# A change to a kernel

A Trainium2 kernel in raw Bass. Each change is traced through the code before it is run; then its result is given, and at the end why.

## The inputs

From the reference program:

~~~python
D_MODEL = 2048
BATCH = 1
SEQ = 512
DEPTH = 1
PLE_DIM = 256
D_CONV = D_MODEL // 2
CONV_K = 3
D_REC = D_MODEL // 2
HG_HEAD_DIM = 128
HG_HEADS = D_REC // HG_HEAD_DIM
HG_VDIM = D_REC // HG_HEADS
CHUNK = 64
EPS = 1e-6
LB_FLOOR = 1e-30
IN_SPLITS = [D_CONV, D_CONV, D_CONV, D_CONV,
             D_REC, D_REC, D_REC, D_REC,
             D_MODEL, D_MODEL]
IN_COLS = sum(IN_SPLITS)
ATTN_WIDTH = D_MODEL // 2
HEAD_DIM_ATTN = 128
N_HEADS_ATTN = ATTN_WIDTH // HEAD_DIM_ATTN
DILATION_PATTERNS = ((128, 1), (512, 4), (2048, 16))
RET_WIDTH = D_MODEL // 2
N_HEADS_RET = 4
RET_V_DIM = RET_WIDTH // N_HEADS_RET
RET_QK_DIM = RET_V_DIM // 2
RET_CHUNK = 128
MIX_WIDTH = ATTN_WIDTH + RET_WIDTH
IN_SPLIT_SIZES = (ATTN_WIDTH, ATTN_WIDTH, ATTN_WIDTH, ATTN_WIDTH,
                  N_HEADS_RET * RET_QK_DIM, N_HEADS_RET * RET_QK_DIM, RET_WIDTH, RET_WIDTH)
IN_PROJ_WIDTH = sum(IN_SPLIT_SIZES)
NORM_EPS = 1e-6
MASK_VALUE = -1e30
_drawn_inputs = setup_inputs
def setup_inputs(seed=0):
    out = dict(first_inputs(seed))
    for name, value in second_inputs(seed + 1).items():
        if name != "x":
            out[name + "_2"] = value
    return out
def setup_inputs(seed=0):
    import zlib
    import numpy as np
    out = dict(_drawn_inputs(seed))
    spreads = {}
    factors = {'norm_mix_g': 3.964,
     'hg_norm_g': 8.0,
     'ple_norm_g': 8.0,
     'final_norm_g': 2.703,
     'norm_gain_2': 8.0,
     'b_ada_2': 3.572,
     'final_gain_2': 2.844}
    for name, (base, spread) in spreads.items():
        noise = np.random.default_rng([zlib.crc32(name.encode()), seed]).standard_normal(out[name].shape)
        drawn = base * np.exp(spread * noise) if base else spread * noise
        out[name] = __import__('jax').numpy.asarray(drawn.astype(out[name].dtype))
    for name, factor in factors.items():
        out[name] = (out[name] * factor).astype(out[name].dtype)
    return out
~~~

## The kernel

This version passes the check below. Parts that the changes do not touch are left out, as marked.

~~~python
from collections import deque
import numpy as np
import concourse.bass as bass
from concourse import mybir
F32 = mybir.dt.float32
F32R = mybir.dt.float32r
F16 = mybir.dt.float16
U16 = mybir.dt.uint16
ALU = mybir.AluOpType
ACT = mybir.ActivationFunctionType
S = 512
D = 2048
# ... lines 13 to 29 left out
class Signal:
    def __init__(self, nc, name, by=1):
        self.sem, self.by, self.n, self.at = nc.alloc_semaphore(name), by, 0, {}
    def step(self, *events):
        self.n += self.by
        for e in events:
            assert e not in self.at, e
            self.at[e] = self.n
        return self.by
class Engine:
    def __init__(self, e):
        self.e, self.met, self.table = e, {}, None
    def wait_ge(self, signal, value):
        if self.met.get(signal, 0) < value:
            self.e.wait_ge(signal.sem, value)
            self.met[signal] = value
# ... lines 46 to 49 left out
def write_out(programs):
    asked = {name: None for name in programs}
    moved = True
    while programs and moved:
        moved = False
        for name in list(programs):
            while True:
                q = asked[name]
                if q is not None and q[1] not in q[0].at:
                    break
                moved = True
                try:
                    asked[name] = programs[name].send(None if q is None else q[0].at[q[1]])
# ... lines 63 to 79 left out
def idle(n):
    for _ in range(n):
        yield
class Turns:
# ... lines 84 to 96 left out
    def rest(self, n):
        if self.specials:
            self.specials.appendleft(idle(n))
# ... lines 100 to 150 left out
HALF = [slice(0, 256), slice(256, 512)]
# ... lines 152 to 162 left out
def build(nc, xT, pT, vec, logits, cst, masks, ident, w_in, w_a, w_b, w_o, w_gate, w_proj,
# ... lines 164 to 166 left out
    T, A, V, G, Y = (Engine(e) for e in (nc.tensor, nc.scalar, nc.vector, nc.gpsimd, nc.sync))
    base = 16512
    def sb(name, shape, dt, at):
        return nc.alloc_sbuf_tensor_at(name, [128] + shape, dt, offset=base + at)
# ... lines 171 to 177 left out
    ONES = ONES_R[:, :].bitcast(F32)
# ... lines 179 to 181 left out
    VV = sb("V", [NVEC], F32, C0 + 3072)
# ... lines 183 to 185 left out
    W0 = C0 + 3680 + 4 * NVEC
# ... lines 187 to 193 left out
    bank = [nc.alloc_psum_tensor(f"bank{i}", [128, 512], F32) for i in range(8)]
    dense = Signal(nc, "dense_matmuls")
    side = Signal(nc, "side_matmuls")
# ... lines 197 to 213 left out
    banks = {}
    shared = [False]
    def take(n, low, high):
        got = [b for b in age if shared[0] or low <= b < high][:n]
        for b in got:
            age.remove(b)
            age.append(b)
        return got
    def special_bank(key, by, event):
        b = take(1, NDENSE, 8)[0]
        banks[key] = b
        was, held[b] = held[b], (by, event)
        return bank[b], was
# ... lines 227 to 229 left out
    def pe_dense(name, xh, xl, ready, swap=False, kmap=None, fed=False, cols=slice(0, 512)):
        nk = NK[name]
        mine = take(4, 0, NDENSE)
        banks[name] = mine
# ... lines 234 to 236 left out
        for k in range(nk):
# ... lines 238 to 245 left out
            for q, i, parts in work:
                kk = kmap[q] if kmap else q
                b = mine[i]
                c = slice(i * 128, i * 128 + 128)
# ... lines 250 to 255 left out
                for j in parts:
# ... lines 257 to 267 left out
                    ins = nc.tensor.matmul(bank[b][:, cols], l, r[:, cols], start=first, stop=final)
                    done = [(name, i)] * (j == 2 and q == nk - 1)
                    done += [("unit", n)] * (j == 2 and k % 2 == 1 and (q, i) == work[-1][:2])
                    if done:
                        ins.then_inc(dense.sem, dense.step(*done))
# ... lines 273 to 276 left out
    def act_dense(name, feed=None, ahead=2):
        for k in range(NK[name]):
            n = FIRST[name] + k // 2
            while made["hi"] < hi_upto(n, k):
                m = made["hi"]
                made["hi"] += 1
                if m == 0:
                    yield from feed.upto(1)
                    A.wait_ge(ld["w0"], (yield ld["w0"], 0))
                    nc.scalar.copy(WH[:, 0, 0], RAW[:, 0, 0]).then_inc(hi.sem, hi.step("first"))
                    A.wait_ge(raw[0], (yield raw[0], 0))
                    nc.scalar.copy(WH[:, 0, 1], RAW[:, 0, 1]).then_inc(hi.sem, hi.step(0))
# ... lines 289 to 292 left out
                nc.scalar.copy(WH[:, m % NSPL], RAW[:, m % NRAW]).then_inc(hi.sem, hi.step(m))
# ... lines 294 to 351 left out
    def ones_sum(out, src, event=None, start=True, stop=True):
        ins = nc.tensor.matmul(out[:, :], ONES, src, start=start, stop=stop)
        if event:
            ins.then_inc(side.sem, side.step(event))
# ... lines 356 to 400 left out
    EE = sb("EE", [2, 512], F32, W0 + 75808)
    XX = sb("XX", [3, 512], F32, W0 + 79904)
    EL = sb("EL", [512], F32R, W0 + 75808)
    EH = sb("EH", [512], F32R, W0 + 79904 + 4096)
    AT = sb("AT", [2560], F32, W0 + 86048)
    TMP = sb("TMP", [2, 512], F32, W0 + 94240)
    ATD = AT[:, :].rearrange("p (c x) -> p c x", x=640)[:, :, 0:128]
    CH = [slice(128 * c, 128 * c + 128) for c in range(4)]
# ... lines 409 to 481 left out
    def norm0_pe():
        b, was = special_bank("r0", dve, ("r0", "m"))
# ... lines 484 to 517 left out
    FU = [EE[:, 0], EE[:, 1], XX[:, 0], XX[:, 1]]
    def forget_act(half):
        c0 = 4 * half
        yield
        if not half:
            yield from idle(5)
# ... lines 524 to 531 left out
        if half:
            for i in range(4):
                A.wait_ge(ev_d, (yield ev_d, (("bg", 0), i)))
        else:
            A.wait_ge(pool, (yield pool, "pad"))
        for i in range(4):
            nc.scalar.activation(FT[i], LF[:, i], ACT.Abs).then_inc(act.sem, act.step(("f_abs", half, i)))
            if i % 2:
                yield
        A.use(LNEXP)
        for i in range(4):
            A.wait_ge(act, (yield act, ("f_abs", half, i)))
            nc.scalar.activation(FT[i], FT[i], ACT.Exp, scale=-1.0
                                 ).then_inc(act.sem, act.step(("f_exp", half, i)))
            if i % 2:
                yield
        A.use(LNEXP)
        for i in range(4):
            A.wait_ge(act, (yield act, ("f_exp", half, i)))
            nc.scalar.activation(FT[i], FT[i], ACT.Ln, bias=1.0).then_inc(act.sem, act.step(("f_ln", half, i)))
            if i % 2:
                yield
        A.wait_ge(dve, (yield dve, "lb_na8"))
        for i in range(4):
            A.wait_ge(dve, (yield dve, ("f_log", half, i)))
            nc.scalar.activation(FU[i], FT[i], ACT.Abs, bias=NA8[:, c0 + i:c0 + i + 1]
                                 ).then_inc(act.sem, act.step(("f_uabs", half, i)))
            if i % 2:
                yield
        A.use(LNEXP)
        for i in range(4):
            A.wait_ge(act, (yield act, ("f_uabs", half, i)))
            nc.scalar.activation(FU[i], FU[i], ACT.Exp, scale=-1.0
                                 ).then_inc(act.sem, act.step(("f_uexp", half, i)))
            if i % 2:
                yield
        A.use(LNEXP)
        for i in range(4):
            A.wait_ge(act, (yield act, ("f_uexp", half, i)))
            nc.scalar.activation(FU[i], FU[i], ACT.Ln, bias=1.0
                                 ).then_inc(act.sem, act.step(("f_uln", half, i)))
            if i % 2:
                yield
    def forget_dve(half):
        c0 = 4 * half
        if half:
            V.wait_ge(dve, (yield dve, ("o", 3)))
        else:
            V.wait_ge(dve, (yield dve, ("r0", "r")))
            V.wait_ge(xhi, (yield xhi, ("h", 3)))
            V.wait_ge(xlo, (yield xlo, ("h", 3)))
        for i in range(4):
            V.wait_ge(dense, (yield dense, (("fl", half), i)))
            src = bank[banks["fl", half][i]][:, :]
            if half:
                nc.vector.tensor_copy(LF[:, i], src).then_inc(ev_d.sem, ev_d.step((("fl", half), i)))
            else:
                nc.vector.tensor_tensor(LF[:, i], src, R0[:, :], ALU.mult
                                        ).then_inc(ev_d.sem, ev_d.step((("fl", half), i)))
        yield
        if not half:
            yield from idle(5)
        yield from idle(2)
        for i in range(4):
            V.wait_ge(act, (yield act, ("f_sig", half, i)))
            nc.vector.tensor_scalar(KK[:, i], KK[:, i], OML[:, c0 + i:c0 + i + 1], None, ALU.mult
                                    ).then_inc(dve.sem, dve.step(("kk", half, i)))
        yield from idle(6)
        for i in range(4):
            V.wait_ge(act, (yield act, ("f_ln", half, i)))
            nc.vector.scalar_tensor_tensor(out=FT[i], in0=LF[:, i], scalar=0.0, in1=FT[i], op0=ALU.min,
                                           op1=ALU.subtract).then_inc(dve.sem, dve.step(("f_ls", half, i)))
        V.wait_ge(act, (yield act, "lb_l1p"))
        for i in range(4):
            V.wait_ge(dve, (yield dve, ("f_ls", half, i)))
            nc.vector.tensor_scalar(FT[i], FT[i], L1P[:, c0 + i:c0 + i + 1], None, ALU.add
                                    ).then_inc(dve.sem, dve.step(("f_log", half, i)))
        yield from idle(6)
        for i in range(4):
            V.wait_ge(act, (yield act, ("f_uln", half, i)))
# ... lines 612 to 631 stand in the diff
                y = 32 * (n % 4)
# ... lines 633 to 684 stand in the diff
        T.wait_ge(was[0], (yield was))
        b2, was = special_bank(("hn", hh), dve, (("hn", hh), "m"))
        T.wait_ge(was[0], (yield was))
# ... lines 688 to 694 stand in the diff
            if c == 3:
                ins.then_inc(side.sem, side.step(("av", hh)))
        yield
        yield
        T.wait_ge(act, (yield act, ("osh", hh)))
        T.wait_ge(dve, (yield dve, ("osl", hh)))
        ones_sum2(b2, EH[:, :], EL[:, :], (("hn", hh), "sum"))
        yield
        yield
    def hgrn_act(i, hh):
        half = hh // 4
        lf, r = LF[:, i], RR[:, :]
        def take(lev):
            A.wait_ge(side, (yield side, ("prod", hh, lev)))
            b = bank[banks["prod", hh, lev]]
            if hh:
                A.wait_ge(side, (yield side, ("av", hh - 1)))
# ... lines 712 to 719 stand in the diff
                               ).then_inc(act.sem, act.step(("take", hh, 9)))
        for lev in range(1, 10):
            h = 1 << (lev - 1)
            E = EE[:, lev % 2]
            def vw(t):
                return t.rearrange("p (n x) -> p n x", x=2 * h)
            A.use(LNEXP)
            if lev == 1:
                A.wait_ge(dve, (yield dve, ("lf", half, i)))
            else:
                A.wait_ge(dve, (yield dve, ("b", hh, lev - 1)))
            if lev > 2:
                A.wait_ge(dve, (yield dve, ("xl", hh, lev - 2)))
            elif hh % 4 == 0:
                A.wait_ge(dve, (yield dve, ("lf", half, 3)))
            elif lev == 1:
                A.wait_ge(dve, (yield dve, (("hn", hh - 1), "r")))
            else:
                A.wait_ge(side, (yield side, (("hn", hh - 1), "sum")))
            nc.scalar.activation(vw(E)[:, :, h:], vw(lf)[:, :, h:], ACT.Exp
                                 ).then_inc(act.sem, act.step(("up", hh, lev)))
            if lev == 1:
                A.wait_ge(pool, (yield pool, ("r", hh)))
            else:
                A.wait_ge(dve, (yield dve, ("rr", hh, lev - 1)))
# ... lines 745 to 753 stand in the diff
                             ).then_inc(act.sem, act.step(("osq", hh)))
        A.wait_ge(act, (yield act, ("osq", hh)))
        nc.scalar.copy(EH[:, :], EE[:, 0]).then_inc(act.sem, act.step(("osh", hh)))
        yield
        yield
        yield
        yield from rsqrt_act(("hn", hh), XX[:, 0], XX[:, 1])
        yield
    def hgrn_dve(i, hh):
        half = hh // 4
        lf, kk, q, r = LF[:, i], KK[:, i], Q[:, i], RR[:, :]
        def take(lev):
            b = bank[banks["prod", hh, lev]]
            if lev == 0:
                at, src = ATD, b[:, :].rearrange("p (c t) -> p c t", c=4)
                msk = MASK[:, 0].unsqueeze(1).broadcast_to([128, 4, 128])
                V.wait_ge(ld["msk"], (yield ld["msk"], 0))
                if hh:
                    V.wait_ge(side, (yield side, ("av", hh - 1)))
                else:
                    V.wait_ge(pool, (yield pool, "at0"))
# ... lines 775 to 795 stand in the diff
                                    ).then_inc(dve.sem, dve.step(("xu", hh, lev)))
            V.wait_ge(act, (yield act, ("low", hh, lev)))
            V.wait_ge(dve, (yield dve, ("kk", half, i)))
            nc.vector.tensor_tensor(vw(X)[:, :, :h], vw(kk)[:, :, :h], vw(E)[:, :, :h], ALU.mult
                                    ).then_inc(dve.sem, dve.step(("xl", hh, lev)))
            if lev < 9:
                if lev > 1:
                    V.wait_ge(dve, (yield dve, ("b", hh, lev - 1)))
                nc.vector.tensor_tensor(vw(r)[:, :, :h], vw(r)[:, :, :h],
                                        vw(lf)[:, :, 2 * h - 1:2 * h].broadcast_to([128, n, h]), ALU.add
                                        ).then_inc(dve.sem, dve.step(("rr", hh, lev)))
                V.wait_ge(dve, (yield dve, ("rr", hh, lev)))
# ... lines 808 to 818 stand in the diff
        nc.vector.tensor_tensor(EL[:, :], EE[:, 0], EH[:, :].bitcast(F32), ALU.subtract
                                ).then_inc(dve.sem, dve.step(("osl", hh)))
        yield
        yield
        yield from rsqrt_dve(("hn", hh), 1.0 / 128, XX[:, 0], XX[:, 1], EE[:, 1])
        V.wait_ge(dve, (yield dve, (("hn", hh), "r")))
        nc.vector.scalar_tensor_tensor(
            out=O[:, hh], in0=bank[banks["av", hh]][:, :], scalar=vcol("hg_g", hh), in1=XX[:, 1],
            op0=ALU.mult, op1=ALU.mult).then_inc(dve.sem, dve.step(("o", hh)))
        yield
    YH = sb("YH", [8, 512], F32R, W0)
    YL = sb("YL", [8, 512], F32R, W0 + 16384)
    M = sb("M", [16, 512], F32, W0 + 49152)
    SG = sb("SG", [4, 512], F32, W0 + 81920)
    AST = sb("AST", [3, 512], F32, W0 + 90112)
    CB = sb("CB", [2, 512], F32, W0 + 96256)
    PART = sb("PART", [192], F32, W0 + 100352)
    SGT = sb("SGT", [512], F32, C0 + 1024)
    def conv_dve(half):
        for i in range(4):
            j = 4 * half + i
            V.wait_ge(ev_d, (yield ev_d, (("xa", half), i)))
            nc.vector.tensor_scalar(YA[:, j], CGB[:, i, 0:512], vcol("conv", j), None, ALU.mult
                                    ).then_inc(dve.sem, dve.step(("conv0", j)))
            V.wait_ge(dve, (yield dve, ("conv0", j)))
            nc.vector.scalar_tensor_tensor(out=YA[:, j], in0=CGB[:, i, 1:513], scalar=vcol("conv", 8 + j),
                                           in1=YA[:, j], op0=ALU.mult, op1=ALU.add
                                           ).then_inc(dve.sem, dve.step(("conv1", j)))
            yield
            V.wait_ge(dve, (yield dve, ("conv1", j)))
            nc.vector.scalar_tensor_tensor(out=YA[:, j], in0=CGB[:, i, 2:514], scalar=vcol("conv", 16 + j),
                                           in1=YA[:, j], op0=ALU.mult, op1=ALU.add
                                           ).then_inc(dve.sem, dve.step(("conv", j)))
            yield
            yield
    def silu_act(name, tmp):
        for i in range(4):
            A.wait_ge(dense, (yield dense, (name, i)))
            if i > 1:
                A.wait_ge(dve, (yield dve, ("silu", name, i - 2)))
            elif name in tmp:
                A.wait_ge(dve, (yield dve, ("silu", tmp[name], i + 2)))
            A.use(SIG)
            nc.scalar.activation(TMP[:, i % 2], bank[banks[name][i]][:, :], ACT.Sigmoid
                                 ).then_inc(act.sem, act.step(("silu", name, i)))
    def silu_dve(name, dst, ready):
        for i in range(4):
            V.wait_ge(act, (yield act, ("silu", name, i)))
            nc.vector.tensor_tensor(TMP[:, i % 2], TMP[:, i % 2], bank[banks[name][i]][:, :], ALU.mult
                                    ).then_inc(ev_d.sem, ev_d.step((name, i)))
            V.wait_ge(ev_d, (yield ev_d, (name, i)))
            V.wait_ge(ready[i][0], (yield ready[i]))
            nc.vector.tensor_tensor(dst[i], dst[i], TMP[:, i % 2], ALU.mult
                                    ).then_inc(dve.sem, dve.step(("silu", name, i)))
    SILU_BEFORE = {("za", 1): ("za", 0), ("og", 0): ("za", 1), ("og", 1): ("og", 0)}
    def split_act(tag, dst, src, made_by, gone=None):
        for k in range(len(made_by)):
            A.wait_ge(made_by[k][0], (yield made_by[k]))
            if gone:
                A.wait_ge(gone[0], (yield gone))
            nc.scalar.copy(dst[:, k], src[:, k]).then_inc(xhi.sem, xhi.step((tag, k)))
            yield
    def split_dve(tag, dst, src, high, n):
        for k in range(n):
            V.wait_ge(xhi, (yield xhi, (tag, k)))
            nc.vector.tensor_tensor(dst[:, k], src[:, k], high[:, k].bitcast(F32), ALU.subtract
                                    ).then_inc(xlo.sem, xlo.step((tag, k)))
            yield
    YA_MADE = [(dve, ("silu", ("za", j // 4), j % 4)) for j in range(8)]
    O_MADE = [(dve, ("silu", ("og", j // 4), j % 4)) for j in range(8)]
    M_MADE = [(dve, ("m", j)) for j in range(16)]
    def load_c(q):
        nc.sync.dma_start(CB[:, q % 2], crow[:, 512 * q:512 * q + 512].partition_broadcast(128)
                          ).then_inc(ld["c"].sem, ld["c"].step(q))
    def load_ada(n):
        s = ld[f"ada{n % 3}"]
        nc.sync.dma_start(AST[:, n % 3], w_ada[n]).then_inc(s.sem, s.step(n))
    def ada_sp():
        Y.wait_ge(xlo, (yield xlo, ("ya", 7)))
        Y.wait_ge(dve, (yield dve, ("silu", ("og", 1), 3)))
# ... lines 899 to 958 left out
    BQ = sb("BQ", [512], F32, W0 + 98688)
# ... lines 960 to 1070 left out
    KR = [sb("KR0", [4, 512], F32R, W0 + 16384), sb("KR1", [4, 512], F32R, W0)]
    VAR = [sb("VR0", [4, 512], F32R, W0 + 24576), sb("VR1", [4, 512], F32R, W0 + 8192)]
    TR = sb("TR", [4, 512], F32R, W0 + 81408)
    PR0 = sb("PR0", [4, 512], F32R, W0 + 16384)
    PP = sb("PP", [2, 512], F32, W0 + 73728)
# ... lines 1076 to 1100 left out
    def high_act(x):
# ... lines 1102 to 1110 left out
        nc.scalar.copy(QH[:, :], q).then_inc(act.sem, act.step((x, "qh")))
        nc.scalar.copy(KH[:, :], k).then_inc(act.sem, act.step((x, "kh")))
# ... lines 1113 to 1129 left out
    def retention_pe(r, left):
        for c in range(4):
            if c == 0:
                yield
            b, was = special_bank(("rs", r, c), dve, ("rp", r, c))
            T.wait_ge(was[0], (yield was))
            T.wait_ge(act, (yield act, (("r", r), "kh")))
            T.wait_ge(dve, (yield dve, (("r", r), "kl")))
            t = slice(128 * c, 128 * c + 128)
# ... lines 1139 to 1141 left out
        for u in range(2):
            b, was = special_bank(("rv", r, u), act, ("ry", r, u))
            T.wait_ge(was[0], (yield was))
            T.wait_ge(act, (yield act, ("rvh", r, u)))
            T.wait_ge(dve, (yield dve, ("rvl", r, u)))
            for c in range(4):
                T.wait_ge(act, (yield act, ("rph", r, c)))
                T.wait_ge(dve, (yield dve, ("rpl", r, c)))
                ins = three(b[:, :], TR[:, 2 + u, 128 * c:128 * c + 128],
                            VR[:, c, 256 * r + 128 * u:256 * r + 128 * u + 128],
                            prob_high("r", r)[:, c], PL2[:, c], start=c == 0, stop=c == 3)
                if c == 3:
                    ins.then_inc(side.sem, side.step(("rv", r, u)))
            yield
        yield
        b, was = special_bank(("rn", r), dve, (("rn", r), "m"))
        T.wait_ge(was[0], (yield was))
# ... lines 1159 to 1164 left out
    def retention_act(r, left):
# ... lines 1166 to 1178 left out
        for u in range(2):
            nc.scalar.copy(TR[:, 2 + u].rearrange("p (c t) -> p c t", c=4),
# ... lines 1181 to 1183 left out
        for c in range(4):
            A.wait_ge(dve, (yield dve, ("rp", r, c)))
            nc.scalar.copy(prob_high("r", r)[:, c], PT[:, c]
# ... lines 1187 to 1189 left out
        for u in range(2):
            A.wait_ge(side, (yield side, ("rv", r, u)))
            nc.scalar.copy(YY[:, 8 + 2 * r + u], bank[banks["rv", r, u]][:, :]
# ... lines 1193 to 1201 left out
        nc.scalar.copy(TQ[:, 1], TN[:, 0]).then_inc(act.sem, act.step(("rsqh", r)))
# ... lines 1203 to 1206 left out
    def retention_dve(r, left):
# ... lines 1208 to 1216 left out
        for u in range(2):
            V.wait_ge(act, (yield act, ("rvh", r, u)))
            v = slice(256 * r + 128 * u, 256 * r + 128 * u + 128)
# ... lines 1220 to 1257 left out
    def attention_pe(h, K, Vt, left):
        half, j = h // 4, h % 4
        def scores(i):
            b, was = special_bank(("as", h, i), dve, ("amax", h, i))
            T.wait_ge(was[0], (yield was))
            T.wait_ge(act, (yield act, (("h", h), "kh")))
            T.wait_ge(dve, (yield dve, (("h", h), "kl")))
            t = slice(128 * i, 128 * i + 128)
# ... lines 1266 to 1270 left out
        for i in range(4):
# ... lines 1272 to 1274 left out
            b, was = special_bank(("at", h, i), dve, ("apl", h, i))
            T.wait_ge(was[0], (yield was))
            T.wait_ge(act, (yield act, ("an", h, i)))
            T.wait_ge(ld["idn"], (yield ld["idn"], 0))
            for c in range(4):
                ins = nc.tensor.transpose(b[:, 128 * c:128 * c + 128], PP[:, i % 2, 128 * c:128 * c + 128],
                                          IDN[:, :])
                if c == 3:
                    ins.then_inc(side.sem, side.step(("at", h, i)))
            yield
        b, was = special_bank(("av", 8 + h), act, ("ay", h))
        T.wait_ge(was[0], (yield was))
# ... lines 1287 to 1290 left out
        for c in range(4):
            ins = three(b[:, :], KR[half][:, j, 128 * c:128 * c + 128],
                        VAR[half][:, c, 128 * j:128 * j + 128], prob_high("h", h)[:, c], PL2[:, c],
                        start=c == 0, stop=c == 3)
            if c == 3:
                ins.then_inc(side.sem, side.step(("ao", h)))
# ... lines 1297 to 1299 left out
    def attention_act(h, left):
# ... lines 1301 to 1309 left out
        for i in range(4):
# ... lines 1311 to 1315 left out
            A.wait_ge(side, (yield side, ("at", h, i)))
# ... lines 1317 to 1320 left out
            nc.scalar.copy(prob_high("h", h)[:, :, 128 * i:128 * i + 128],
                           bank[banks["at", h, i]][:, :].rearrange("p (c t) -> p c t", c=4)
# ... lines 1323 to 1325 left out
            if i == 2:
# ... lines 1327 to 1330 left out
                nc.scalar.copy(KR[h // 4][:, h % 4].rearrange("p (c t) -> p c t", c=4),
# ... lines 1332 to 1338 left out
        nc.scalar.copy(YY[:, h], bank[banks["av", 8 + h]][:, :]).then_inc(act.sem, act.step(("ay", h)))
        left.discard(h)
        yield
    def attention_dve(h, left):
        sl = -float(2.0 ** -(h + 1))
        def soft(i):
# ... lines 1345 to 1347 left out
            if i > 1:
                V.wait_ge(side, (yield side, ("at", h, i - 2)))
            elif h:
                V.wait_ge(side, (yield side, ("at", h - 1, i + 2)))
# ... lines 1352 to 1357 left out
        def low(i):
            t = slice(128 * i, 128 * i + 128)
            V.wait_ge(act, (yield act, ("apt", h, i)))
            nc.vector.tensor_tensor(PL2[:, :, t], bank[banks["at", h, i]][:, :].rearrange("p (c t) -> p c t", c=4),
# ... lines 1362 to 1379 left out
        for i in range(4):
# ... lines 1381 to 1391 left out
            else:
                Vt = kv(h)[1]
                v = slice(128 * (h % 4), 128 * (h % 4) + 128)
# ... lines 1395 to 1422 left out
    def feed_y_act():
        for k in KORDER:
            A.wait_ge(dve, (yield dve, ("gated", k)))
            A.wait_ge(dense, (yield dense, ("unit", FIRST["z", 4] + k // 2)))
            nc.scalar.copy(XH[:, k], YY[:, k]).then_inc(xhi.sem, xhi.step(("y", k)))
# ... lines 1428 to 1435 left out
    def pe():
# ... lines 1437 to 1458 left out
        turns.specials.append(idle(8))
# ... lines 1460 to 1464 left out
        for g in range(4):
            yield from pe_dense(("gb", g), XH, XL, "h")
            if g == 3:
# ... lines 1468 to 1470 left out
                turns.specials.append(idle(16))
# ... lines 1472 to 1474 left out
        for g in range(4):
            yield from pe_dense(("proj", g), PH, PL, "p")
            if g == 0:
                b, was = special_bank("r_ple", dve, ("r_ple", "m"))
                T.wait_ge(was[0], (yield was))
                T.wait_ge(pool, (yield pool, ("acc1", 15)))
                ones_sum(b, AC[:, 0], ("r_ple", "sum"))
                turns.specials.append(idle(16))
# ... lines 1483 to 1517 left out
        turns.specials.append(idle(2))
# ... lines 1519 to 1521 left out
    def second_norm_pe():
        yield from idle(5)
        keys = ("r_12", "r_1", "bias")
        taken = [special_bank(key, dve, "bias" if key == "bias" else (key, "m")) for key in keys]
# ... lines 1526 to 1528 left out
        for n, key in enumerate(keys[:2]):
            b, was = taken[n]
            T.wait_ge(was[0], (yield was))
# ... lines 1532 to 1535 left out
        yield from idle(8)
        b, was = taken[2]
        T.wait_ge(was[0], (yield was))
        T.wait_ge(dve, (yield dve, ("bq", 15)))
        for i in range(4):
            t = slice(128 * i, 128 * i + 128)
            ins = nc.tensor.matmul(b[:, t], BQ[:, t], ONES, start=True, stop=True)
        ins.then_inc(side.sem, side.step("bias"))
        yield
    def out_norm_pe(h):
        b, was = special_bank(("r_out", h), dve, ("r_out", h, "m"))
        T.wait_ge(was[0], (yield was))
        T.wait_ge(pool, (yield pool, ("acc3", 11)))
        nc.tensor.matmul(b[:, HALF[h]], ONES, A2[:, HALF[h]], start=True, stop=False)
        for i in range(4):
            T.wait_ge(act, (yield act, ("sq3", 12 + i, h)))
            ins = nc.tensor.matmul(b[:, HALF[h]], ONES, G2[:, i, HALF[h]], start=False, stop=i == 3)
            if i == 3:
                ins.then_inc(side.sem, side.step(("r_out", h, "sum")))
    def act_program():
# ... lines 1556 to 1561 left out
        for half in range(2):
# ... lines 1563 to 1580 left out
            for i in range(4):
                A.wait_ge(dense, (yield dense, (("iv", half), i)))
                nc.scalar.copy(VN[:, i], bank[banks["iv", half][i]][:, :]
# ... lines 1584 to 1587 left out
            for i in range(4):
                A.wait_ge(dense, (yield dense, (("cg", half), i)))
                A.wait_ge(dve, (yield dve, ("lf", half, 3)))
                nc.scalar.copy(CGB[:, i, 2:], bank[banks["cg", half][i]][:, :]
# ... lines 1592 to 1635 left out
        for g in range(4):
            yield from act_dense(("wo", g), None if g else m_feed)
            if g == 0:
# ... lines 1639 to 1641 left out
                for k in range(2):
                    nc.scalar.copy(PH[:, k], PR[:, k]).then_inc(xhi.sem, xhi.step(("p", k)))
# ... lines 1644 to 1656 left out
        for g in range(4):
            yield from act_dense(("proj", g))
            for i in range(4):
# ... lines 1660 to 1662 left out
                nc.scalar.copy(XT[:, j], bank[banks["proj", g][i]][:, :]
# ... lines 1664 to 1667 left out
        for g in range(4):
            if g == 3:
                turns.specials.append(idle(2))
# ... lines 1671 to 1714 left out
        for half in range(2):
            yield from act_dense(("vr", half))
            A.wait_ge(spilled, (yield spilled, 15))
            for i in range(4):
                A.wait_ge(dense, (yield dense, (("vr", half), i)))
                nc.scalar.copy(V2[:, i, 512 * half:512 * half + 512], bank[banks["vr", half][i]][:, :]
# ... lines 1721 to 1725 left out
        for half in range(2):
# ... lines 1727 to 1734 left out
            for name, dst in (("ka", K), ("va", Vt)):
                yield from act_dense((name, half))
                A.wait_ge(side, (yield side, ("rv", 3 if half else 1, 1)))
                for i in range(4):
                    A.wait_ge(dense, (yield dense, ((name, half), i)))
                    nc.scalar.copy(dst[:, i], bank[banks[name, half][i]][:, :]
# ... lines 1741 to 1743 left out
        for zb in ZBASE:
            if zb == 4:
                turns.chores.append(idle(5))
# ... lines 1747 to 1762 left out
            if zb != 4:
                turns.chores.append(idle(4))
# ... lines 1765 to 1809 left out
    def out_norm_act(h):
        if h == 0:
            yield from idle(4)
# ... lines 1813 to 1818 left out
    def out_norm_dve(h):
        m, y, t = (N2[:, i, HALF[h]] for i in range(3))
        if h == 0:
            yield from idle(4)
# ... lines 1823 to 1850 left out
    def out_sp(h):
        if h == 0:
            yield from idle(7)
        for k in range(0, 16, 2):
            last = k + (k >= 12)
            Y.wait_ge(dve, (yield dve, ("out", last, h)))
# ... lines 1857 to 1859 left out
    def second_norm_act():
        yield from idle(2)
# ... lines 1862 to 1864 left out
        yield from idle(2)
# ... lines 1866 to 1871 left out
    def second_norm_dve():
# ... lines 1873 to 1890 left out
        yield from idle(2)
# ... lines 1892 to 1904 left out
    def dve_program():
# ... lines 1906 to 2012 left out
        for g in range(4):
            if g == 3:
                turns.specials.append(idle(2))
# ... lines 2016 to 2036 left out
        turns.specials.append(idle(4))
# ... lines 2038 to 2057 left out
        for zb in ZBASE:
            if zb == 4:
                turns.chores.append(idle(5))
# ... lines 2061 to 2076 left out
        for g in range(5):
            yield from dve_dense(("out", g), y_feed["dve"])
            c = HALF[g - 3] if g > 2 else slice(0, 512)
# ... lines 2080 to 2090 left out
    def pool_program():
        G.wait_ge(dense, (yield dense, (("fl", 0), 3)))
        nc.gpsimd.memset(AT[:, 0:2048], 0.0).then_inc(pool.sem, pool.step("at0"))
        nc.gpsimd.memset(CGB[:, :, 0:2], 0.0).then_inc(pool.sem, pool.step("pad"))
        for hh in range(8):
# ... lines 2096 to 2124 left out
    def sp():
# ... lines 2126 to 2147 left out
        turns.specials.append(idle(8))
# ... lines 2149 to 2163 left out
        def load_rest():
            yield from idle(5)
            yield from load_xt(2)
            yield from idle(4)
# ... lines 2168 to 2180 left out
        turns.specials.append(idle(6))
# ... lines 2182 to 2210 left out
    for lev in range(1, 8):
        h = 1 << (lev - 1)
        masks.append((s // (2 * h) == t // (2 * h)) & (s % (2 * h) < h) & (t % (2 * h) >= h))
    return cst, np.concatenate(masks, 1).astype(np.uint16), np.eye(128, dtype=np.float32)
# ... lines 2215 to 2241 left out
~~~

## The check

Each version is built for the chip and then run in the instruction-level simulator with its race detector on. The run must end, and the outputs must be finite and agree with the reference within bounds. A version can fail by a data race, a semaphore race, a deadlock, NaN or inf, wrong values, a read of memory that it has not written, or a refusal by the build. The simulator fills memory that was never written with NaN and refuses most reads of bytes that still belong to an earlier tile. The race detector takes semaphore waits and drains, with what follows from them, as order. Queue order serves between TensorE's matmuls and transposes, except in the row-tile case below; on another engine it does not order a compute instruction's write after an earlier compute instruction's read, whatever the distance. It also counts as data races, when nothing orders them, two engines on one PSUM bank and 32-partition quadrant, reads included; two matmuls from different row tiles of one tiling mode into one bank and quadrant; and two Pool instructions in which different Q7 cores both read or both write the same 16 partitions, the cores being counted from each operand's start partition. A wait on an engine's compute instruction covers its earlier compute instructions. Most reads of SBUF or PSUM bytes last written under another tensor's name are refused, padding included.

## Change 1, to the kernel above

~~~diff
--- before.py
+++ after.py
@@ -612,20 +612,24 @@
             nc.vector.scalar_tensor_tensor(
                 out=LF[:, i], in0=FT[i], scalar=A8[:, c0 + i:c0 + i + 1], in1=FU[i], op0=ALU.max,
                 op1=ALU.add).then_inc(dve.sem, dve.step(("lf", half, i)))
+    XX4 = sb("XX4", [512], F32, W0 + 98336)
+    def level_rows(lev):
+        return XX4[:, :] if lev % 4 == 3 else XX[:, lev % 4]
     def late(t, lev):
         h = 1 << (lev - 1)
         return t.rearrange("p (n x) -> p n x", x=2 * h)[:, :, h:]
     def hgrn_pe(i, hh):
         half = hh // 4
         kk, q = KK[:, i], Q[:, i]
-        def product_bank(lev):
-            took = (act if lev > 7 else dve, ("take", hh, lev))
-            b, was = special_bank(("prod", hh, lev), *took)
+        def product_bank(levels, by, last):
+            b, was = special_bank(("prod", hh, levels[0]), by, ("take", hh, last))
+            for lev in levels:
+                banks["prod", hh, lev] = banks["prod", hh, levels[0]]
             if was:
                 T.wait_ge(was[0], (yield was))
             return b
         def diagonal():
-            b = yield from product_bank(0)
+            b = yield from product_bank((0,), dve, 0)
             T.wait_ge(dve, (yield dve, ("kk", half, i)))
             T.wait_ge(ev_d, (yield ev_d, (("q", half), i)))
             for n in range(16):
@@ -633,52 +637,55 @@
                 t = slice(32 * n, 32 * n + 32)
                 ins = nc.tensor.matmul(b[y:y + 32, t], kk[:, t], q[:, t], start=True, stop=True, tile_position=(0, y))
             ins.then_inc(side.sem, side.step(("prod", hh, 0)))
-        def within_halves(lev):
+        def within_halves(lev, b, at):
             h = 1 << (lev - 1)
-            b = yield from product_bank(lev)
             T.wait_ge(dve, (yield dve, ("xl", hh, lev)))
             w = 32 if lev < 6 else 64
             for n in range(512 // w):
                 y = w * n % 128
-                t = XX[:, lev % 3, w * n:w * n + w]
-                ins = nc.tensor.matmul(b[y:y + w, w // 2 * n:w // 2 * n + w // 2].rearrange("p (n x) -> p n x", x=h), t,
+                t = level_rows(lev)[:, w * n:w * n + w]
+                c = slice(at + w // 2 * n, at + w // 2 * n + w // 2)
+                ins = nc.tensor.matmul(b[y:y + w, c].rearrange("p (n x) -> p n x", x=h), t,
                                        late(t, lev), start=True, stop=True, tile_position=(0, y))
             ins.then_inc(side.sem, side.step(("prod", hh, lev)))
-        def across_halves():
-            b = yield from product_bank(7)
+        def across_halves(b):
             T.wait_ge(dve, (yield dve, ("xl", hh, 7)))
+            x = level_rows(7)
             for c in range(4):
-                ins = nc.tensor.matmul(b[0:64, 64 * c:64 * c + 64], XX[:, 1, 128 * c:128 * c + 64],
-                                       XX[:, 1, 128 * c + 64:128 * c + 128], start=True, stop=True,
+                ins = nc.tensor.matmul(b[0:64, 64 * c:64 * c + 64], x[:, 128 * c:128 * c + 64],
+                                       x[:, 128 * c + 64:128 * c + 128], start=True, stop=True,
                                        tile_position=(0, 0))
             ins.then_inc(side.sem, side.step(("prod", hh, 7)))
-        def across_chunks():
+        def across_chunks(b, b9):
             end = slice(256, 512)
-            b = yield from product_bank(8)
             T.wait_ge(dve, (yield dve, ("xl", hh, 8)))
-            nc.tensor.matmul(b[:, CH[0]], XX[:, 2, CH[0]], XX[:, 2, CH[1]], start=True, stop=True)
-            nc.tensor.matmul(b[:, CH[1]], XX[:, 2, CH[2]], XX[:, 2, CH[3]], start=True, stop=True
+            x = level_rows(8)
+            nc.tensor.matmul(b[:, 256:384], x[:, CH[0]], x[:, CH[1]], start=True, stop=True)
+            nc.tensor.matmul(b[:, 384:512], x[:, CH[2]], x[:, CH[3]], start=True, stop=True
                              ).then_inc(side.sem, side.step(("prod", hh, 8)))
-            b = yield from product_bank(9)
             T.wait_ge(dve, (yield dve, ("xl", hh, 9)))
-            nc.tensor.matmul(b[:, 0:256], XX[:, 0, CH[0]], XX[:, 0, end], start=True, stop=True)
-            nc.tensor.matmul(b[:, end], XX[:, 0, CH[1]], XX[:, 0, end], start=True, stop=True
+            x = level_rows(9)
+            nc.tensor.matmul(b9[:, 0:256], x[:, CH[0]], x[:, end], start=True, stop=True)
+            nc.tensor.matmul(b9[:, end], x[:, CH[1]], x[:, end], start=True, stop=True
                              ).then_inc(side.sem, side.step(("prod", hh, 9)))
         yield
+        yield
         yield from diagonal()
-        yield from within_halves(1)
-        yield
-        yield
-        for lev in (2, 4):
-            yield from within_halves(lev)
-            yield from within_halves(lev + 1)
-            yield
-            yield
-        yield from within_halves(6)
-        yield from across_halves()
-        yield
-        yield
-        yield from across_chunks()
+        b = yield from product_bank((1, 2), dve, 2)
+        yield from within_halves(1, b, 0)
+        yield from within_halves(2, b, 256)
+        yield
+        yield from idle(3)
+        for lev in (3, 5):
+            b = yield from product_bank((lev, lev + 1), dve, lev + 1)
+            yield from within_halves(lev, b, 0)
+            yield from within_halves(lev + 1, b, 256)
+        yield
+        yield from idle(3)
+        b = yield from product_bank((7, 8), act, 8)
+        b9 = yield from product_bank((9,), act, 9)
+        yield from across_halves(b)
+        yield from across_chunks(b, b9)
         yield
         yield
         b, was = special_bank(("av", hh), dve, ("o", hh))
@@ -688,7 +695,7 @@
         for j in range(4):
             T.wait_ge(ev_a, (yield ev_a, (("iv", half), j)))
         T.wait_ge(dve, (yield dve, ("take", hh, 7)))
-        T.wait_ge(act, (yield act, ("take", hh, 9)))
+        T.wait_ge(act, (yield act, ("take", hh, 8)))
         for c in range(4):
             ins = nc.tensor.matmul(b[:, 128 * c:512], VN[:, c, 128 * i:128 * i + 128], AT[:, 640 * c:512 * c + 512],
                                    start=c == 0, stop=c == 3)
@@ -712,8 +719,9 @@
             else:
                 A.wait_ge(pool, (yield pool, "at0"))
             if lev == 8:
-                nc.scalar.copy(AT[:, 128:256], b[:, 0:128]).then_inc(act.sem, act.step())
-                nc.scalar.copy(AT[:, 1408:1536], b[:, 128:256]).then_inc(act.sem, act.step(("take", hh, 8)))
+                A.wait_ge(dve, (yield dve, ("take", hh, 7)))
+                nc.scalar.copy(AT[:, 128:256], b[:, 256:384]).then_inc(act.sem, act.step())
+                nc.scalar.copy(AT[:, 1408:1536], b[:, 384:512]).then_inc(act.sem, act.step(("take", hh, 8)))
             else:
                 av = AT[:, 0:1024].rearrange("p (c t) -> p c t", c=2)[:, :, 256:512]
                 nc.scalar.copy(av, b[:, :].rearrange("p (c t) -> p c t", c=2)
@@ -745,9 +753,11 @@
             nc.scalar.activation(vw(E)[:, :, :h], vw(r)[:, :, :h], ACT.Exp
                                  ).then_inc(act.sem, act.step(("low", hh, lev)))
             yield
-        yield
+            if lev == 6:
+                yield
+        yield
+        yield from take(9)
         yield from take(8)
-        yield from take(9)
         yield
         A.wait_ge(side, (yield side, ("av", hh)))
         nc.scalar.activation(EE[:, 0], bank[banks["av", hh]][:, :], ACT.Square
@@ -775,21 +785,21 @@
             else:
                 h = 1 << (lev - 1)
                 at = ATD.rearrange("p c (n x) -> p c n x", x=2 * h)[:, :, :, h:]
-                src = b[:, 0:256].rearrange("p (c n x) -> p c n x", c=4, x=h)
+                src = (b[:, 256:512] if lev in (2, 4, 6) else b[:, 0:256]).rearrange("p (c n x) -> p c n x", c=4, x=h)
                 msk = late(MASK[:, lev], lev).unsqueeze(1).broadcast_to([128, 4, 64 // h, h])
                 V.wait_ge(dve, (yield dve, ("take", hh, lev - 1)))
             V.wait_ge(side, (yield side, ("prod", hh, lev)))
             nc.vector.copy_predicated(at, msk, src).then_inc(dve.sem, dve.step(("take", hh, lev)))
         for lev in range(1, 10):
             h, u = 1 << (lev - 1), lev % 2
-            E, X = EE[:, u], XX[:, lev % 3]
+            E, X = EE[:, u], level_rows(lev)
             n = S // (2 * h)
             def vw(t):
                 return t.rearrange("p (n x) -> p n x", x=2 * h)
             V.wait_ge(act, (yield act, ("up", hh, lev)))
             V.wait_ge(ev_d, (yield ev_d, (("q", half), i)))
-            if lev > 3:
-                V.wait_ge(side, (yield side, ("prod", hh, lev - 3)))
+            if lev > 4:
+                V.wait_ge(side, (yield side, ("prod", hh, lev - 4)))
             elif hh % 4:
                 V.wait_ge(dve, (yield dve, ("o", hh - 1)))
             nc.vector.tensor_tensor(vw(X)[:, :, h:], vw(q)[:, :, h:], vw(E)[:, :, h:], ALU.mult
@@ -808,11 +818,13 @@
                 nc.vector.tensor_tensor(vw(lf)[:, :, h:], vw(lf)[:, :, h:],
                                         vw(lf)[:, :, h - 1:h].broadcast_to([128, n, h]), ALU.add
                                         ).then_inc(dve.sem, dve.step(("b", hh, lev)))
-            if lev > 2 and lev % 2:
-                yield from take(lev - 3)
-                yield from take(lev - 2)
-            yield
-        yield
+            for due in {4: (0, 1), 5: (2,), 7: (3, 4), 8: (5, 6)}.get(lev, ()):
+                yield from take(due)
+            yield
+            if lev == 6:
+                yield
+        yield
+        yield from take(7)
         yield
         yield
         V.wait_ge(act, (yield act, ("osh", hh)))
~~~

### Trace

1. The diff, hunk by hunk.
- Hunk 1: new tensor `XX4` at `W0 + 98336`, 512 fp32; `level_rows` rotates four row buffers; `product_bank` takes one PSUM bank for a group of levels, released by `("take", hh, last)`.
- Hunk 2: `within_halves` receives the bank and a column offset, `across_halves` the bank, `across_chunks` two banks; groups are (0), (1,2), (3,4), (5,6), (7,8), (9); yields are moved.
- Hunk 3: the "av" matmuls wait on act `("take", hh, 8)` instead of 9.
- Hunk 4: ACT take(8) waits on dve take 7 and reads columns 256:512.
- Hunk 5: ACT runs take(9) before take(8); an extra yield after level 6.
- Hunk 6: DVE take reads 256:512 for levels 2, 4, 6; the row guard becomes `prod lev - 4`.
- Hunk 7: new schedule of DVE takes; take(7) moves after the loop.

2. `XX4` bytes. It spans 98336 to 100384. `TMP` is 94240 + 4096 = 98336, so it starts exactly at the end of `TMP`. `AT` spans 86048 to 96288. `XX4` overlaps `AST` row 2 (94208 to 96256 is row 2, so no overlap), `CB` (96256 to 100352), `PART` (from 100352) and `BQ` (98688). It ends below `PART`'s end at 101120, so the space total does not grow. `ada_sp` waits `("silu", ("og", 1), 3)` on dve, which follows the last head's DVE work. The last PE read of `XX4` (prod 7) is ordered before dve take 7, so the `CB` loads come later. Under the name `XX4`, both halves are written (`xu`, `xl`) at levels 3 and 7 before PE reads after `("xl", hh, lev)`. Tensors of lines 357 to 400 that may sit at these bytes are left out.

3. Row rotation. Levels 1 to 9 use XX1, XX2, XX4, XX0, XX1, XX2, XX4, XX0, XX1. Level 5 overwrites XX1 after `prod 1`, level 7 overwrites XX4 after `prod 3`, level 9 overwrites XX1 after `prod 5`. Each matches `lev - 4`. Level 4 writes XX0 under `("o", hh - 1)`, which follows the previous head's rsqrt and, through take and "av", its prod 8. At `hh % 4 == 0`, `FU` holds XX0 and XX1, released through act `up`, which waits `("lf", half, 3)`. Level 2 writes XX2, aliased by `EH`; the level-2 `up` waits the `hn` sum, as for level 2 before. This closes.

4. Column counts. For `lev < 6`: 16 matmuls of 16 columns, at + 0 to at + 256. For level 6: 8 matmuls of 32 columns, 256 to 512. Level 7 writes 0:256 on partitions 0 to 63; level 8 writes 256:384 and 384:512. The reads in steps 5 to 7 use the same ranges. Every matmul has `start=True, stop=True`, so clearing written-bits changes no data.

5. Bank (1,2). PE writes level 1 into columns 0:256 and increments `side` at prod 1, then writes level 2 into 256:512 after `T.wait_ge(dve, ("xl", hh, 2))`. DVE take(1) reads this bank on all 128 partitions and its own wait is `V.wait_ge(side, ("prod", hh, 1))`. The Trainium skill, "PSUM — Partial Sum Buffer", states that two engines on one bank and quadrant collide even on disjoint columns. So take(1) has to follow prod 2. The schedule puts takes (0, 1) in level 4. The DVE waits on `side` before that point are prod 0 and prod 1 of this head: at level 4, `lev > 4` is false, so no row guard is issued. Its waits on act are `up`/`low` of level 4. Act at levels 3 and 4 waits only on dve (`b`, `xl lev-2`, `rr`); its `side` wait at level 2 names the previous head's `hn` sum. No chain from the level-2 matmuls reaches take(1) inside `hgrn`.

6. Does PE wait for take(1) instead? Level 2 waits only `xl 2`, which DVE increments before take(1). That orders neither access after the other. The remaining path would be a wait on `dense` or `side` from interleaved dense work, by DVE itself or by ACT ahead of an `up`/`low` that DVE waits for, since a wait on a TensorE instruction covers earlier ones. PE issues levels 1 and 2 in its third turn (two yields first). DVE issues take(1) in its fourth turn, one turn later. A dense result waited on by DVE in that one turn and produced after level 2 could order them only occasionally, not for all eight heads. `Turns` and `dve_dense` are left out. On the printed lines the PE write of level 2 and the DVE read of take(1) on one bank are unordered.

7. Banks (3,4) and (5,6). take(3) is issued in level 7, where the row guard waits `prod 3` only; take(3) waits prod 3; level 4's matmuls into the same bank wait `xl 4` only. Act `up 7` waits only dve. The same gap stands for take(3). take(5) is issued in level 8, after take(4) and the guard `prod 4`, and waits prod 5; these `side` waits do not cover level 6's matmuls into that bank. In each head take(3) against level 4 repeats the fault.

8. Bank (7,8). DVE take(7) waits prod 7; level 8's matmuls write the same bank after `xl 8`. DVE's highest earlier `side` wait is prod 6. The PE write and DVE read are again unordered. The ACT/DVE pair is closed by `A.wait_ge(dve, ("take", hh, 7))`. Release by act take 8 covers take 7 through that wait.

9. Release and "av" waits. Bank (1,2) is released by dve take 2, which waits prod 2 and take 1. The "av" matmuls wait act take 8, now issued after take 9, so it covers both copies. All `AT` writers are covered with dve take 7.

10. Deadlock. Each head takes six product banks plus "av" and "hn". `NDENSE` is left out. With four rotating banks: 0→a, (1,2)→b, (3,4)→c, (5,6)→d, (7,8)→a waits take 0, 9→b waits take 2, "av"→c waits take 4. Take 0 is due at level 4 and take 2 at level 5, neither needing prod 7 or later. DVE level 7 needs prod 3, which needs `xl 3` and bank c. Take(5,6) needs `xl 6`. No cycle among the specials appears; the interleave with dense work depends on the unprinted `Turns`.

11. Weighing. Values, shapes and row reuse trace correctly. A deadlock through the dense interleave is possible but not shown. The unordered PE write and DVE read on a shared bank (steps 5 to 8) occur three times (takes 1, 3 and 7) in each of eight heads, and only unprinted dense waits could order them. The first is expected at head 0, take(1) against the level-2 matmuls. The forecast is a data race by PSUM bank conflict.

Verdict before the run: it fails with a data race (chance of passing: 22 in 100).

### Result

The version failed with a data race.

~~~text
PsumBankConflict: PSUM bank conflict (core 0): DVE READ(bank7) and the earlier PE WRITE(bank7) both use PSUM bank 7, partitions 0-31, and nothing orders them: the earlier instruction is PE instruction #669 and engine DVE is only synchronized with PE instructions through #656.
Prior Instruction I-1565 :  PE Matmult out=[dt.float32@bank7_set+448:[[512, 32], [1, 16]]] in=[dt.float32@XX_76_set+1410:[[1536, 128], [4, 8], [1, 2]], dt.float32@XX_76_set+1408:[[1536, 128], [1, 32]]] start_tensor_calc=True stop_tensor_calc=True tile_size=(128, 32) tile_position=(0, 0) 
Current Instruction I-1657 : DVE CopyPredicated wait:S[side_matmuls]>=3 out=[dt.float32@AT_79_set+1:[[2560, 128], [640, 4], [2, 64]]] in=[dt.uint16@MASK_57_set+129:[[1024, 128], [0, 4], [2, 64]], dt.float32@bank7_set:[[512, 128], [1, 256]]]  update:S[dve_work]++1
~~~

## Trying a fix

Step 5 already found it. The PE write at `bank7_set+448` is level 2, n = 12 (256 + 192), reading row XX2 at 1024 + 384. The DVE read of columns 0:256 with mask offset 129 is take(1). Its wait, `side_matmuls` >= 3, reaches only PE #656, before #669. Steps 7 and 8 name the same gap for takes 3 and 7.

~~~diff
--- before.py
+++ after.py
@@ -789,5 +789,5 @@
                 msk = late(MASK[:, lev], lev).unsqueeze(1).broadcast_to([128, 4, 64 // h, h])
                 V.wait_ge(dve, (yield dve, ("take", hh, lev - 1)))
-            V.wait_ge(side, (yield side, ("prod", hh, lev)))
+            V.wait_ge(side, (yield side, ("prod", hh, lev + lev % 2)))
             nc.vector.copy_predicated(at, msk, src).then_inc(dve.sem, dve.step(("take", hh, lev)))
         for lev in range(1, 10):
~~~

Takes 1, 3, 5 and 7 now wait for products 2, 4, 6 and 8, the last matmuls of their banks; even takes keep their waits. Each later product needs only an `xl` that DVE issues before the take, and PE issues it in the same turn as its partner, so no cycle appears. No bytes or semaphores are added. What remains is a hidden fault in `XX4`'s left-out neighbours or in the unprinted turn order. Chance of passing: 85 in 100.

The patched version passed the check.

The run confirms that no race, deadlock or wrong value is left in the simulator; the patched version was not run on a chip. The patch cures the fault and keeps the shared banks. Odd takes can no longer overlap their partner's matmuls. "Each later product needs only an `xl`" is false: its group also waits for the bank's release, `T.wait_ge(was[0], (yield was))`. No run tested the waits of takes 3, 5 and 7 alone.

## Why change 1 failed

The rule is in the message and in the Trainium skill, "PSUM — Partial Sum Buffer": two engines that access one bank and quadrant at the same time collide, even on disjoint columns. Before the change each level took a bank of its own and held it until its take, so a take's wait on its own product covered every PE write made there in that time.

A chip would be harmed when the two accesses overlap: the page gives `PSUM_COLLISION`, status 1004, and wrong reads (not run).

The trace in hindsight. Step 5 decided it, and step 6 excluded the reverse order. The message confirms that pair and shows that no interleaved wait covered the PE write there.

Step 2 says "`XX4` overlaps `AST` row 2": false. `AST` ends at 90112 + 6144 = 96256, below 98336, as its own bracket states.

Step 6 guessed about the left-out `Turns` and dense waits ("only occasionally"). Step 10 assumed four rotating banks with `NDENSE` left out. Step 2 left the tensors of omitted lines open.

The patched version's simulator pass leaves no reported fault from `XX4` aliasing or the row rotation, and no deadlock, although its waits are stricter.

To carry over. When a change packs several matmul results into one PSUM bank, check that each ScalarE or VectorE access to that bank and quadrant is ordered against every matmul of the group, not only the one that wrote its own columns.
